# A change to a kernel

A Trainium2 kernel in Tile for eight cores. Each change is traced through the code before it is run; then its result is given, and at the end why.

## The inputs

From the reference program:

~~~python
D_MODEL = 1024
BATCH = 1
SEQ = 256
DEPTH = 2
CHUNK = 64
Q_BLOCK = 128
SPARSE_Q_BLOCK = 64
TOKEN_BLOCK = 128
D_MIX = D_MODEL
DIFF_WIDTH = D_MIX // 2
DSA_WIDTH = D_MIX - DIFF_WIDTH
DIFF_HEAD_DIM = 64
DIFF_V_DIM = 2 * DIFF_HEAD_DIM
DIFF_HEADS = DIFF_WIDTH // DIFF_V_DIM
DSA_HEAD_DIM = 64
DSA_HEADS = DSA_WIDTH // DSA_HEAD_DIM
IDX_HEADS = 4
IDX_DIM = 64
IDX_TOPK_MAX = 256
DIFF_QK_COLS = DIFF_HEADS * 2 * DIFF_HEAD_DIM
DIFF_V_COLS = DIFF_HEADS * DIFF_V_DIM
DSA_COLS = DSA_HEADS * DSA_HEAD_DIM
IDX_Q_COLS = IDX_HEADS * IDX_DIM
IN_WIDTHS = (DIFF_QK_COLS, DIFF_QK_COLS, DIFF_V_COLS, DSA_COLS, DSA_COLS, DSA_COLS, IDX_Q_COLS, IDX_DIM, IDX_HEADS)
V_SEGMENTS = (2, 5)
IN_COLS = sum(IN_WIDTHS)
PEER_HEADS = 8
PEER_N_KEYS = 128
PEER_N_EXPERTS = PEER_N_KEYS * PEER_N_KEYS
PEER_QUERY_DIM = 256
PEER_HALF_DIM = PEER_QUERY_DIM // 2
PEER_TOPK = 16
PLE_DIM = 256
LN_EPS = 1e-5
DEEPNORM_ALPHA = (2 * DEPTH) ** 0.25
DEEPNORM_BETA = (8 * DEPTH) ** -0.25
~~~

The reference program's inputs, by name, type and shape, before any split over the cores:

~~~text
x: bfloat16 [1, 256, 1024]
p: bfloat16 [2, 1, 256, 256]
ln_in_g: bfloat16 [1024]
ln_in_b: bfloat16 [1024]
w_in: bfloat16 [2, 1024, 3396]
w_out: bfloat16 [2, 1024, 1024]
diff_lambda: bfloat16 [2, 4, 64]
diff_subln_g: bfloat16 [2, 128]
ln1_g: bfloat16 [2, 1024]
ln1_b: bfloat16 [2, 1024]
peer_wq: bfloat16 [2, 1024, 2048]
peer_subkeys: bfloat16 [2, 8, 2, 128, 128]
peer_u: bfloat16 [2, 16384, 1024]
peer_v: bfloat16 [2, 16384, 1024]
ple_wg: bfloat16 [2, 1024, 1024]
ple_bg: bfloat16 [2, 1024]
ple_wp: bfloat16 [2, 256, 1024]
ln2_g: bfloat16 [2, 1024]
ln2_b: bfloat16 [2, 1024]
~~~

## The kernel

This version passes the check below. Parts that the changes do not touch are left out, as marked.

~~~python
import math
from concourse import mybir
import concourse.bass as bass
from concourse.masks import make_identity
BF = mybir.dt.bfloat16
F32 = mybir.dt.float32
U32 = mybir.dt.uint32
ALU = mybir.AluOpType
ACT = mybir.ActivationFunctionType
AX = mybir.AxisListType
RG = [list(range(8))]
ALL8 = ("core_a", "core_b", "hbm")
# ... lines 13 to 26 left out
        "peer_wq": (None, None, ALL8),
        "peer_subkeys": (None, ALL8, None, None, None),
        "peer_u": (None, ALL8, None),
        "peer_v": (None, ALL8, None),
    }
def kernel(tc, ins, outs):
# ... lines 33 to 39 stand in the diff
        with tc.manual_schedule(engines={E.PE, E.DVE, E.Activation, E.SP, E.Pool}):
            _body(tc, nc, ins, outs[0], pid, cp, wp, sp, ap, psA, psT, psB)
def _body(tc, nc, ins, out, pid, cp, wp, sp, ap, psA, psT, psB):
    grp = pid // 2
    half = pid % 2
    V, S, P, T = nc.vector, nc.scalar, nc.gpsimd, nc.tensor
    SYNC = mybir.DependencyInfo(mybir.DependencyClass.Sync, mybir.DependencyReason.DATA)
    def after(load, inst):
        tc.add_manual_dep(load.ins, inst.ins.name, SYNC, reason="paced load")
    xs = ap.tile([32, 1024], BF, name="xs", tag="ln_st")
    nc.sync.dma_start(out=xs[:], in_=ins["x"][0])
    S.preload_act_table_set("natural_log_exp_and_others")
    vrow0 = cp.tile([16, 128], BF, name="vrow0")
    for i, nm in enumerate(("ln_in_g", "ln_in_b")):
        S.dma_start(out=vrow0[i * 8:i * 8 + 8, :], in_=ins[nm].rearrange("(k p) -> k p", p=128))
    voff = {nm: i * 16 for i, nm in enumerate(("ln1_g", "ln1_b", "ln2_g", "ln2_b"))}
    voff["sub"] = 64
    queue = []
    W = {}
    def bulk(tile, dst, src, paced):
        d = nc.sync.dma_start(out=dst, in_=src)
        if paced is not None:
            after(d, paced)
    def feed(n, paced=None):
        for _ in range(n):
            if queue:
                queue.pop(0)(paced)
    def lazy(key, mk):
        if key not in W:
            W[key] = mk()
        return W[key]
    def q_w(l):
        src = ins["w_in"][l]
        def mk():
            return wp.tile([128, 8, 1092], BF, name="w_in_sb", tag="w")
        def idx(paced):
            t = lazy(("w", l), mk)
            bulk(t, t[:, :, 768:1092], src[:, 3072:3396].rearrange("(k p) c -> p k c", p=128), paced)
        queue.append(idx)
        for s in (0, 1, 3, 4, 2, 5):
            def seg(paced, s=s):
                t = lazy(("w", l), mk)
                bulk(t, t[:, :, s * 128:(s + 1) * 128],
                     src[:, bass.ds(grp * 128 + s * 512, 128)].rearrange("(k p) c -> p k c", p=128), paced)
            queue.append(seg)
    def q_mat(key, name, l, tag):
        src = ins[name][l].rearrange("(k p) c -> p k c", p=128)
        for k in range(8):
            def one(paced, k=k):
                t = lazy((key, l), lambda: wp.tile([128, 8, 1024], BF, name=key + "_sb", tag=tag))
                bulk(t, t[:, k, :], src[:, k, :], paced)
            queue.append(one)
    def q_wq(l):
        src = ins["peer_wq"][l].rearrange("(k p) c -> p k c", p=128)
        for k in range(2):
            def one(paced, k=k):
                t = lazy(("wq", l), lambda: wp.tile([128, 8, 256], BF, name="wq_sb"))
                bulk(t, t[:, k * 4:k * 4 + 4, :], src[:, k * 4:k * 4 + 4, :], paced)
            queue.append(one)
    def q_wp(l):
        src = ins["ple_wp"][l].rearrange("(k p) c -> p k c", p=128)
        def one(paced):
            t = lazy(("wp", l), lambda: wp.tile([128, 2, 1024], BF, name="wp_sb"))
            bulk(t, t[:], src, paced)
        queue.append(one)
    def q_v(l):
        src = ins["peer_v"][l].rearrange("(i j) d -> j i d", j=128)
        for i in range(16):
            def one(paced, i=i):
                t = lazy(("v", l), lambda: wp.tile([128, 16, 1024], BF, name="v_sb", tag="v"))
                bulk(t, t[:, i, :], src[:, i, :], paced)
            queue.append(one)
    uraw = {0: [], 1: []}
    def q_u(l, i0, i1):
        src = ins["peer_u"][l].rearrange("(i j) d -> j i d", j=128)
        for i in range(i0, i1):
            def one(paced, i=i):
                t = sp.tile([128, 1024], BF, name="u_raw")
                uraw[l].append(t)
                bulk(t, t[:], src[:, i, :], paced)
            queue.append(one)
    q_w(0)
    feed(1)
# ... lines 123 to 130 stand in the diff
    P.memset(tbias[:], -0.5 * FBASE / FRES)
    tab = cp.tile([128, 8, 4], F32, name="tab")
    for c in range(8):
        P.memset(tab[:, c, 0:1], float(128 * (c % 2)))
        P.memset(tab[:, c, 1:2], -(2.0 ** (-2 * (c // 2) - 2)))
        P.memset(tab[:, c, 2:3], float(c * 32))
        P.memset(tab[:, c, 3:4], float(c % 2))
    core = cp.tile([128, 1, 4], F32, name="core")
    ios = ap.tile([128, 256], F32, name="ios", tag="iacc")
    P.iota(ios[:], pattern=[[1, 256]], base=0, channel_multiplier=0, allow_small_or_imprecise_dtypes=True)
    iop = ap.tile([128, 256], F32, name="iop", tag="ln_xc")
    P.iota(iop[:], pattern=[[1, 256]], base=0, channel_multiplier=-1, allow_small_or_imprecise_dtypes=True)
    qz = cp.tile([128, 8, 128], BF, name="qz")
    P.memset(qz[:], 0.0)
    mx = cp.tile([128, 8, 2, 32], BF, name="mx")
    P.memset(mx[:], 0.0)
    self_f = cp.tile([128, 2, 32], F32, name="self_f")
    P.iota(self_f[:], pattern=[[128, 2], [-1, 32]], base=0, channel_multiplier=1, allow_small_or_imprecise_dtypes=True)
    iotar = cp.tile([128, 128, 8], BF, name="iotar")
# ... lines 150 to 171 stand in the diff
    S.dma_start(out=vrow[64:66, :], in_=ins["diff_subln_g"][:, :])
    lamv = ap.tile([128, 512], BF, name="lamv", tag="gsd1")
    S.dma_start(out=lamv[:], in_=ins["diff_lambda"].rearrange("l a d -> (l a d)").unsqueeze(0).to_broadcast([128, 512]))
    skr = cp.tile([128, 4, 128], BF, name="skr")
    late_dma = []
    late_dma.append(S.dma_start(out=skr[:], in_=ins["peer_subkeys"].rearrange("l h c k d -> k (l h c) d")))
    prow = cp.tile([32, 2, 256], BF, name="prow")
# ... lines 179 to 194 stand in the diff
            n = cc.remote_dma_broadcast_einops(dst, src, remote_sem=recv, repeat=pat)
            cc.wait_inc(recv, n, acquire=[dst])
    def alltoall(dst, src, pat):
        with tc.collective(replica_groups=RG, shared_outs=[dst], sems=1) as cc:
            (recv,) = cc.sems
            n = cc.remote_dma_broadcast_einops(dst, src, remote_sem=recv, rearrange=pat)
            cc.wait_inc(recv, n, acquire=[dst])
    def send(cc, i, dst, src, buf):
        n = cc.remote_dma_broadcast_einops(dst, src, remote_sem=cc.sems[i], rearrange="R p S f -> S p R f")
        cc.wait_inc(cc.sems[i], n, acquire=[buf])
    def gather_h(hb, nm, tag):
        t = ap.tile([128, 8, 8, 32], BF, name=nm, tag=tag)
        allgather(t[:].rearrange("p r k t -> p r (k t)"), hb[:].rearrange("p k t -> p (k t)"), "R p f -> S p R f")
        return t
    for d in late_dma:
        after(d, hb_i)
    hT = gather_h(hb, "hT", "R1")
    q_u(0, 0, 5)
    q_mat("wo", "w_out", 0, "wo")
    q_u(0, 5, 11)
    q_wq(0)
    q_u(0, 11, 16)
    for i in (1, 2, 5):
        queue.insert(i, queue.pop({1: 5, 2: 6, 5: 7}[i]))
    feed(10, hb_i)
    V.tensor_copy(core[:], tab[:, bass.ds(pid, 1), :])
    c128h, cslope, ct0, chalf = (core[:, 0, i:i + 1] for i in range(4))
    def mk_wik(l):
        w = W[("w", l)]
        wik = ap.tile([128, 8, 128], BF, name="wik")
        W[("wik", l)] = wik
        V.tensor_copy(wik[:, :, 0:64], w[:, :, 1024:1088])
        V.tensor_copy(wik[:, :, 64:128], w[:, :, 1024:1088])
    mk_wik(0)
    ce = cp.tile([128, 1], F32, name="ce")
    V.memset(ce[0:64, :], 64.0)
    V.memset(ce[64:128, :], 128.0)
    V.tensor_add(ce[:], ce[:], c128h)
    vmask = cp.tile([128, 256], F32, name="vmask")
    V.tensor_scalar(vmask[:], ios[:], ce[:, 0:1], NEG, op0=ALU.is_ge, op1=ALU.mult)
    dist = ap.tile([128, 256], F32, name="dist", tag="ln_xn")
    dist2 = ap.tile([128, 256], F32, name="dist2", tag="iacc")
# ... lines 237 to 251 stand in the diff
    skT = cp.tile([128, 4, 128], BF, name="skT")
# ... lines 253 to 266 stand in the diff
        P.tensor_scalar(sel[:], self_f[:], ct0, None, op0=ALU.is_equal)
    late_pool()
    lscr = ap.tile([128, 64], F32, name="lscr", tag="osq")
    small = []
    def late_b():
# ... lines 272 to 274 left out
        S.activation(lexp[:], lsum[:], ACT.Exp)
        vps = psT.tile([128, 66], BF, name="tp")
        T.transpose(vps[:], vrow[:], ident[0:66, 0:66])
        small.append(lambda: V.tensor_copy(vec[:], vps[:]))
        for l in range(2):
            small.append(lambda l=l: V.tensor_sub(nlam[:, l:l + 1], lexp[:, l, 1:2], lexp[:, l, 0:1]))
            gs = vec[:, voff["sub"] + l:voff["sub"] + l + 1]
            small.append(lambda l=l, gs=gs: V.tensor_scalar(gsub[:, l:l + 1], gs, 1.0 - lam_init[l], None, op0=ALU.mult))
            small.append(lambda l=l: V.tensor_scalar_add(nlam[:, l:l + 1], nlam[:, l:l + 1], -lam_init[l]))
    def late_c():
        skp = psT.tile([128, 4, 128], BF, name="tp")
        for i in range(4):
            T.transpose(skp[:, i, :], skr[:, i, :], ident[:])
        S.copy(skT[:], skp[:])
        ptp = psT.tile([128, 4, 32], BF, name="tp")
        for l in range(2):
            for k in range(2):
                T.transpose(ptp[:, l * 2 + k, :], prow[:, l, k * 128:(k + 1) * 128], ident[0:32, 0:32])
        S.copy(pT[:], ptp[:])
# ... lines 294 to 331 stand in the diff
            for _ in range(n):
                T.matmul(ps[:], lhsT=ident[:], rhs=iotar[:, 0:64, :].rearrange("p a b -> p (a b)"), start=True, stop=True)
    UT = {}
    ucount = {0: 0, 1: 0}
    def units(l, n, eng):
        for _ in range(n):
            i = ucount[l]
            if i >= 16:
                return
            if l not in UT:
                UT[l] = wp.tile([128, 16, 8, 128], BF, name="UT", tag="UT")
            while not uraw[l]:
                feed(1)
            ucount[l] += 1
            u = uraw[l].pop(0)
            tp = psT.tile([128, 8, 128], BF, name="tp")
            for k in range(8):
                T.transpose(tp[:, k, :], u[:, k * 128:(k + 1) * 128], ident[:])
            if eng == "S":
                S.copy(UT[l][:, i], tp[:])
            else:
                V.tensor_copy(UT[l][:, i], tp[:])
    warm(6)
    for l in range(2):
        w = W[("w", l)]
        wik = W[("wik", l)]
        hq = ap.tile([128, 8, 128], BF, name="hq")
        V.tensor_copy(hq[:].rearrange("p k (r t) -> p r k t", r=4), hT[:, bass.ds(half * 4, 4)])
        hN = ap.tile([128, 8, 256], BF, name="hN", tag="R2")
        V.tensor_copy(hN[:].rearrange("p k (r t) -> p r k t", r=8), hT[:])
        def projT(c0, n, q, wt=None):
            ps = psA.tile([128, n], F32, name="mm")
            for k in range(8):
                lw = w[:, k, c0:c0 + 128] if wt is None else wt[:, k, :]
                T.matmul(ps[:], lhsT=lw, rhs=hq[:, k, :] if q else hT[:, :, k, :], start=(k == 0), stop=(k == 7))
# ... lines 367 to 369 left out
        S.copy(ikT[:], ikp[:])
        for a in range(2):
            ps = projT(768 + a * 128, 128, True)
            V.tensor_copy(qz[0:64, a * 2, :], ps[0:64, :])
            if a == 0:
                S.copy(qz[64:128, a * 2 + 1, :], ps[64:128, :])
            else:
                V.tensor_copy(qz[64:128, a * 2 + 1, :], ps[64:128, :])
        iwp = psA.tile([128, 4], F32, name="mm")
        for k in range(8):
            T.matmul(iwp[:], lhsT=hq[:, k, :], rhs=w[:, k, 1088:1092], start=(k == 0), stop=(k == 7))
        iw = ap.tile([128, 4], F32, name="iw")
        feed(4, V.tensor_copy(iw[:], iwp[:]))
        acc = ap.tile([128, 256], F32, name="iacc", tag="iacc")
        rls = []
        for a in range(2):
            dp = psB.tile([128, 2, 256], F32, name="pb")
            for b in range(2):
                T.matmul(dp[:, b, :], lhsT=qz[:, a * 2 + b, :], rhs=ikT[:], start=True, stop=True)
# ... lines 389 to 393 left out
        for a in range(2):
            for b in range(2):
                V.scalar_tensor_tensor(acc[:], rls[a][:, b, :], iw[:, a * 2 + b:a * 2 + b + 1], prev[:], op0=ALU.mult, op1=ALU.add)
# ... lines 397 to 406 left out
        ps = projT(0, 128, True)
        S.mul(qz[0:64, 4, :], ps[0:64, :], 0.125)
        S.mul(qz[64:128, 5, :], ps[64:128, :], 0.125)
        ps = projT(128, 256, False)
        dkT = ap.tile([128, 256], BF, name="dkT")
        S.copy(dkT[:], ps[:])
        if l == 0:
            late_b()
        units(l, 1, "S")
        dsp = psB.tile([128, 2, 256], F32, name="pb")
        for m in range(2):
            T.matmul(dsp[:, m, :], lhsT=qz[:, 4 + m, :], rhs=dkT[:], start=True, stop=False)
            T.matmul(dsp[:, m, :], lhsT=ident[:], rhs=biasd[:], start=False, stop=True)
        topk_max(0)
        topk_rep(0)
        feed(4, topk_max(1))
# ... lines 423 to 427 left out
        units(l, 1, "S")
        ps = projT(384, 128, True)
        S.mul(qz[0:64, 6, :], ps[0:64, :], 0.125)
        S.mul(qz[64:128, 7, :], ps[64:128, :], 0.125)
        ps = projT(512, 256, False)
        skTt = ap.tile([128, 256], BF, name="skTt")
        S.copy(skTt[:], ps[:])
        dpe = ap.tile([128, 2, 256], BF, name="dpe")
        dsm = ap.tile([128, 2], F32, name="dsm")
        for m in range(2):
            S.activation(dpe[:, m, :], dsp[:, m, :], ACT.Exp, bias=dmx[:, m:m + 1], accum_out=dsm[:, m:m + 1])
        units(l, 1, "S")
        vv = ap.tile([128, 2, 256], BF, name="vv")
        for tk in range(2):
            ps = psA.tile([128, 2, 128], F32, name="mm")
            for c, c0 in ((0, 256), (1, 640)):
                for k in range(8):
                    T.matmul(ps[:, c, :], lhsT=hN[:, k, tk * 128:(tk + 1) * 128], rhs=w[:, k, c0:c0 + 128], start=(k == 0), stop=(k == 7))
            S.copy(vv[:, tk, :], ps[:].rearrange("p a b -> p (a b)"))
# ... lines 447 to 454 left out
        S.mul(dp0[:], dpe[:, 0, :], drc[:, 0:1])
        feed(3, topk_max(4))
        topk_rep(4)
        dp1 = ap.tile([128, 256], BF, name="dp1")
        S.mul(dp1[:], dpe[:, 1, :], dc1[:, 0:1])
        topk_max(5)
        topk_rep(5)
        feed(2, topk_max(6))
# ... lines 463 to 466 left out
        for m in range(2):
            ssp = psB.tile([128, 256], F32, name="pb")
            T.matmul(ssp[:], lhsT=qz[:, 6 + m, :], rhs=skTt[:], start=True, stop=False)
            T.matmul(ssp[:], lhsT=ident[:], rhs=(biass if m == 0 else biasd)[:], start=False, stop=False)
            ssps.append(ssp)
        warm(2)
        tp = psA.tile([128, 2, 128], F32, name="mm")
        for k in range(2):
            for j, dpx in enumerate((dp0, dp1)):
                T.matmul(tp[:, k, :], lhsT=dpx[:, k * 128:(k + 1) * 128], rhs=ident[:], start=(j == 0), stop=(j == 1))
        wdT = ap.tile([128, 2, 128], BF, name="dfwT")
        S.copy(wdT[:], tp[:])
        ops = psA.tile([128, 128], F32, name="mm")
        for k in range(2):
            T.matmul(ops[:], lhsT=wdT[:, k, :], rhs=vv[:, k, 0:128], start=(k == 0), stop=(k == 1))
        osq = ap.tile([128, 128], F32, name="osq", tag="osq")
        oss = ap.tile([128, 1], F32, name="oss")
        S.activation(osq[:], ops[:], ACT.Square, accum_out=oss[:])
        olg = ap.tile([128, 1], F32, name="olg")
        S.activation(olg[:], oss[:], ACT.Ln, scale=1.0 / 128.0, bias=epst[:])
        orr = ap.tile([128, 1], F32, name="orr")
        S.activation(orr[:], olg[:], ACT.Exp, scale=-0.5)
        on = ap.tile([128, 128], BF, name="on")
        S.mul(on[:], ops[:], orr[:, 0:1])
        selm = ap.tile([128, 256], BF, name="selm")
        selm_i = V.tensor_scalar(selm[:], acc[:], -2e38, NEG, op0=ALU.is_gt, op1=ALU.mult)
        feed(1, selm_i)
# ... lines 494 to 497 left out
        spn = ap.tile([128, 2, 256], BF, name="spn")
        spT = ap.tile([128, 4, 128], BF, name="spT")
        for m in range(2):
            T.matmul(ssps[m][:], lhsT=ident[:], rhs=selm[:], start=False, stop=True)
        osp = psA.tile([128, 128], F32, name="mm")
# ... lines 503 to 513 stand in the diff
        for m in range(2):
            tp = psA.tile([128, 2, 128], BF, name="mm")
            for k in range(2):
                T.transpose(tp[:, k, :], spn[:, m, k * 128:(k + 1) * 128], ident[:])
            V.tensor_copy(spT[:, m * 2:m * 2 + 2, :], tp[:])
        for m in range(2):
            for k in range(2):
                T.matmul(osp[m * 64:(m + 1) * 64, :], lhsT=vv[:, k, 128 + m * 64:128 + (m + 1) * 64], rhs=spT[:, m * 2 + k, :], start=(k == 0), stop=(k == 1))
        mx_i = V.tensor_copy(mx[:, bass.ds(half * 4, 4), 1, :], osp[:].rearrange("p (s t) -> p s t", s=4))
        mr = ap.tile([128, 4, 2, 64], BF, name="mr")
        alltoall(mr[:].rearrange("p g h f -> p (g h) f"), mx[:].rearrange("p s a t -> p s (a t)"), "R p S f -> S p R f")
# ... lines 525 to 531 stand in the diff
        xb = ap.tile([128, 8, 32], BF, name="ln_xb")
        sq = ap.tile([128, 8, 32], BF, name="ln_sq")
        x32 = ap.tile([128, 8, 32], F32, name="ln_x32", tag="ln_st")
        wps = []
        for h in range(2):
            ps = psB.tile([128, 4, 32], F32, name="pb")
            for dt in range(4):
                for k in range(8):
# ... lines 540 to 547 stand in the diff
            S.activation(sq[:, hs], xb[:, hs], ACT.Square)
        for h in range(2):
# ... lines 550 to 570 stand in the diff
        swf = sw[:].bitcast(F32)
        tv = ap.tile([128, 2, 2, 16], F32, name="ptv")
        sw2 = ap.tile([128, 2, 2, 128], F32, name="psw2", tag="psw2")
        def q_mm(ps, c, ks):
            for k in ks:
                T.matmul(ps[:], lhsT=wq[:, k, c * 128:(c + 1) * 128], rhs=h1T[:, :, k, :], start=(k == 0), stop=(k == 7))
        def s_mm(c):
            ps = psA.tile([128, 2, 128], F32, name="mm")
            for tt in range(2):
                T.matmul(ps[:, tt, :], lhsT=qT[:, c, tt * 128:(tt + 1) * 128], rhs=skT[:, l * 2 + c, :], start=True, stop=True)
            return ps
        def s_top(c, ps):
            V.scalar_tensor_tensor(sw[:, c], ps[:].bitcast(I32), -128,
                                   ioki[:].unsqueeze(1).to_broadcast([128, 2, 128]), op0=ALU.bitwise_and, op1=ALU.bitwise_or)
# ... lines 585 to 590 left out
        qp0 = psA.tile([128, 256], F32, name="mm")
        q_mm(qp0, 0, range(8))
        qt_i = V.tensor_copy(qT[:, 0, :], qp0[:])
        feed(4, qt_i)
        qp1 = psA.tile([128, 256], F32, name="mm")
        q_mm(qp1, 1, range(4))
        sp0 = s_mm(0)
# ... lines 598 to 604 stand in the diff
            assert ucount[l] > i2 * 2 + b
            if b == 0:
                fps_[i2] = psB.tile([128, 2, 256], F32, name="pb")
            ps = fps_[i2]
            for k in range(8):
                T.matmul(ps[:, b, :], lhsT=UT[l][:, i2 * 2 + b, k, :], rhs=h1T[:, :, k, :], start=(k == 0), stop=(k == 7))
            if b == 1:
                S.activation(gel[:, i2 * 2:i2 * 2 + 2, :], ps[:], ACT.Gelu)
            if i2 < 6:
                units(l, 1, "S")
        def first_half(i2s):
# ... lines 616 to 622 stand in the diff
        jj = ap.tile([128, 2, 16], I32, name="pjj")
        tii = V.tensor_scalar(ii[:], tvi[:, 0], 127, 7, op0=ALU.bitwise_and, op1=ALU.logical_shift_left)
        feed(4, tii)
        V.tensor_scalar(jj[:], tvi[:, 1], 127, None, op0=ALU.bitwise_and)
        tvv = tv[:].rearrange("p c t k -> p (c t) k")
        dv = ap.tile([128, 4, 16], F32, name="pdv")
        V.tensor_sub(dv[:], tvv, tvv[:, :, 0:1].to_broadcast([128, 4, 16]))
        dq = ap.tile([128, 2, 2, 16], F32, name="pdq")
        V.tensor_scalar(dq[:].rearrange("p c t k -> p (c t) k"), dv[:], FMIN, FRES, op0=ALU.max, op1=ALU.mult)
# ... lines 632 to 634 left out
        for a0, na, nb in BLOCKS:
            for eng, dst, x0, x1 in ((V, cf, dq[:, 0], dq[:, 1]), (P, cpay, ii[:], jj[:])):
                eng.tensor_tensor(dst[:, :, o:o + na * nb].rearrange("p t (a b) -> p t a b", a=na),
                                x0[:, :, a0:a0 + na].unsqueeze(3).to_broadcast([128, 2, na, nb]),
                                x1[:, :, 0:nb].unsqueeze(2).to_broadcast([128, 2, na, nb]), ALU.add)
# ... lines 640 to 657 left out
        S.activation(gth[:], dec[:, 2], ACT.Tanh, scale=0.5 / FRES, bias=tbias[:])
# ... lines 659 to 662 left out
        first_half(range(2, 4))
        gd = ap.tile([128, 2, 16], F32, name="gd")
        V.tensor_scalar(gd[:], gth[:], -1.0, 1.0, op0=ALU.mult, op1=ALU.add)
# ... lines 666 to 669 left out
        for tt in range(2):
            V.tensor_scalar(ge[:, tt, :], gdr[:, tt, :], 2.0, -16.0, op0=ALU.mult, op1=ALU.add, accum_out=gs[:, tt:tt + 1])
        gr = ap.tile([128, 2], F32, name="gr")
        V.reciprocal(gr[:], gs[:])
        pk_i = V.scalar_tensor_tensor(pk[:, :, 2, :], ge[:], -1.0, gr[:].unsqueeze(2).to_broadcast([128, 2, 16]), op0=ALU.add, op1=ALU.mult)
        pka = ap.tile([128, 8, 2, 3, 16], BF, name="pka")
# ... lines 676 to 681 stand in the diff
        for c in range(3):
            for tt in range(2):
                T.matmul(rp[:, c, :], lhsT=pkb[:, tt * 3 + c].rearrange("p r k -> p (r k)"), rhs=sel[:, tt, :], start=(tt == 0), stop=(tt == 1))
        rt = ap.tile([128, 3, 32], BF, name="rt")
        V.tensor_copy(rt[:], rp[:])
        oh2 = wp.tile([128, 4, 2, 128, 8], BF, name="oh2", tag="w")
# ... lines 688 to 734 stand in the diff
        r32 = ap.tile([128, 8, 32], F32, name="r32")
        vsb = W[("v", l)]
        if l == 0:
            q_w(1)
            q_u(1, 0, 5)
            queue.insert(3, queue.pop(7))
            queue.insert(4, queue.pop(8))
        def resid(hh):
            ps = psA.tile([128, 8, 16], F32, name="mm")
            for r in range(8):
                T.matmul(ps[:].rearrange("p k t -> p (k t)"), lhsT=ident[:], rhs=pr[:, hh, r].rearrange("p k t -> p (k t)"), start=(r == 0), stop=(r == 7))
# ... lines 746 to 761 stand in the diff
        resid(0)
        if l == 0:
            mk_wik(1)
        gps = []
        for h in range(2):
            ps = psB.tile([128, 4, 32], F32, name="pb")
            T.matmul(ps[:].rearrange("p k t -> p (k t)"), lhsT=bgr[:, l, :], rhs=dlt[:, h * 4:h * 4 + 4, :].rearrange("p k t -> p (k t)"), start=True, stop=False)
            gps.append(ps)
        warm(3)
        rb_i = resid(1)
        warm(2)
        feed(9, rb_i)
        wg = W[("wg", l)]
        for h in range(2):
            ps = gps[h]
            for d4 in range(4):
                dt = h * 4 + d4
                for k in range(8):
                    T.matmul(ps[:, d4, :], lhsT=wg[:, k, dt * 128:(dt + 1) * 128], rhs=rb[:, k, :], start=False, stop=(d4 == 3 and k == 7))
        gt = ap.tile([128, 8, 32], F32, name="gt", tag="ln_xg")
        gm = ap.tile([128, 8, 32], F32, name="gm", tag="ln_xn")
        xb = ap.tile([128, 8, 32], BF, name="ln_xb")
        sq = ap.tile([128, 8, 32], BF, name="ln_sq")
        x32 = ap.tile([128, 8, 32], F32, name="ln_x32", tag="ln_st")
        hs = [slice(0, 4), slice(4, 8)]
        for h in range(2):
            S.activation(gt[:, hs[h]], gps[h][:], ACT.Tanh, scale=0.5)
        S.preload_act_table_set("natural_log_exp_and_others")
        for h in range(2):
            V.scalar_tensor_tensor(gm[:, hs[h]], gt[:, hs[h]], 1.0, pph[:, hs[h]], op0=ALU.add, op1=ALU.mult)
        for h in range(2):
            V.tensor_add(xb[:, hs[h]], gm[:, hs[h]], r32[:, hs[h]])
# ... lines 794 to 820 stand in the diff
            cc.wait_inc(cc.sems[h], n, acquire=[fas[h][:]])
    for h in range(2):
        nc.sync.dma_start(out=out[0].rearrange("(r t) (h d) -> h t r d", r=8, h=2)[h], in_=fas[h][:])
~~~

## The check

Each version is built for the chip and then run in the instruction-level simulator with its race detector on. The run must end, and the outputs must be finite and agree with the reference within bounds. A version can fail by a data race, a semaphore race, a deadlock, NaN or inf, wrong values, a read of memory that it has not written, or a refusal by the build. The simulator fills memory that was never written with NaN and refuses most reads of bytes that still belong to an earlier tile. Tile gives a tile its slot at its first write; tiles of one tag take their slots in the order in which the code first writes them, while other ready work may be reordered; a deadlock over slots is found when the kernel is built. The race detector takes semaphore waits and drains, with what follows from them, as order. Queue order serves between TensorE's matmuls and transposes, except in the row-tile case below; on another engine it does not order a compute instruction's write after an earlier compute instruction's read, whatever the distance. It also counts as data races, when nothing orders them, two engines on one PSUM bank and 32-partition quadrant, reads included; two matmuls from different row tiles of one tiling mode into one bank and quadrant; and two Pool instructions in which different Q7 cores both read or both write the same 16 partitions, the cores being counted from each operand's start partition. A wait on an engine's compute instruction covers its earlier compute instructions. Most reads of SBUF or PSUM bytes last written under another tensor's name are refused, padding included.

## Change 1, to the kernel above

~~~diff
--- before.py
+++ after.py
@@ -33,7 +33,7 @@
     nc = tc.nc
     E = mybir.EngineType
     with tc.sbuf_pool(name="const", bufs=1) as cp, tc.sbuf_pool(name="wts", bufs=1) as wp, \
-            tc.sbuf_pool(name="stage", bufs=5) as sp, tc.sbuf_pool(name="act", bufs=1) as ap, \
+            tc.sbuf_pool(name="stage", bufs=6) as sp, tc.sbuf_pool(name="act", bufs=1) as ap, \
             tc.psum_pool(name="psA", bufs=4) as psA, tc.psum_pool(name="psT", bufs=2) as psT, \
             tc.psum_pool(name="psB", bufs=2) as psB:
         pid = nc.partition_id()
@@ -123,8 +123,8 @@
     feed(1)
     ident = cp.tile([128, 128], BF, name="ident")
     make_identity(nc, ident[:])
-    identf = cp.tile([32, 32], F32, name="identf")
-    make_identity(nc, identf[:])
+    onesb = cp.tile([128, 128], BF, name="onesb")
+    P.memset(onesb[:], 1.0 / 1024.0)
     epst = cp.tile([128, 1], F32, name="epst")
     P.memset(epst[:], EPS)
     tbias = cp.tile([128, 1], F32, name="tbias")
@@ -150,22 +150,51 @@
     P.iota(iotar[:], pattern=[[-1, 128], [0, 8]], base=127, channel_multiplier=0, allow_small_or_imprecise_dtypes=True)
     ioki = cp.tile([128, 128], I32, name="ioki")
     P.iota(ioki[:], pattern=[[-1, 128]], base=127, channel_multiplier=0)
-    bst = cp.tile([32, 2, 6], F32, name="bst")
-    for k in range(2):
-        V.bn_stats(bst[:, k, :], xs[:, k * 512:(k + 1) * 512])
-    mv = cp.tile([32, 2], F32, name="mv")
-    V.bn_aggr(mv[:], bst[:])
-    rl0 = cp.tile([32, 1], F32, name="rl0")
-    S.activation(rl0[:], mv[:, 1:2], ACT.Ln, bias=epst[0:32, :])
-    rs0 = cp.tile([32, 1], F32, name="rs0")
-    S.activation(rs0[:], rl0[:], ACT.Exp, scale=-0.5)
+    vec = cp.tile([128, 66], F32, name="vec")
+    vec0 = cp.tile([128, 16], F32, name="vec0")
+    def ln_T(xb, sq, x32, gcol, bcol, last=False, vec=None):
+        ps = psA.tile([128, 2, 32], F32, name="mm")
+        for a, src in ((0, xb), (1, sq)):
+            for k in range(8):
+                T.matmul(ps[:, a, :], lhsT=onesb[:], rhs=src[:, k, :], start=(k == 0), stop=(k == 7))
+        m2 = ap.tile([128, 32], F32, name="ln_nm2")
+        S.activation(m2[:], ps[:, 0, :], ACT.Square)
+        var = ap.tile([128, 32], F32, name="ln_var")
+        V.tensor_sub(var[:], ps[:, 1, :], m2[:])
+        mean = ap.tile([128, 32], F32, name="ln_mean")
+        V.tensor_copy(mean[:], ps[:, 0, :])
+        lg = ap.tile([128, 32], F32, name="ln_lg")
+        S.activation(lg[:], var[:], ACT.Ln, bias=epst[:])
+        rstd = ap.tile([128, 32], F32, name="ln_rstd")
+        S.activation(rstd[:], lg[:], ACT.Exp, scale=-0.5)
+        xc = ap.tile([128, 8, 32], F32, name="ln_xc", tag="ln_xc")
+        xg = ap.tile([128, 8, 32], F32, name="ln_xg", tag="ln_xg")
+        for eng, a, b in ((V, 0, 6), (P, 6, 8)):
+            eng.tensor_sub(xc[:, a:b], x32[:, a:b], mean[:].unsqueeze(1).to_broadcast([128, b - a, 32]))
+            eng.tensor_mul(xg[:, a:b], xc[:, a:b], vec[:, gcol + a:gcol + b].unsqueeze(2).to_broadcast([128, b - a, 32]))
+        xn = ap.tile([128, 8, 32], F32, name="ln_xn", tag="ln_xn")
+        hb = ap.tile([128, 8, 32], BF, name="ln_hb")
+        for h in range(2):
+            hs = slice(h * 4, h * 4 + 4)
+            V.tensor_mul(xn[:, hs], xg[:, hs], rstd[:].unsqueeze(1).to_broadcast([128, 4, 32]))
+        for h in range(2):
+            hs = slice(h * 4, h * 4 + 4)
+            hb_i = V.tensor_add(hb[:, hs], xn[:, hs], vec[:, bcol + h * 4:bcol + h * 4 + 4].unsqueeze(2).to_broadcast([128, 4, 32]))
+        h32 = ap.tile([128, 8, 32], F32, name="ln_h32")
+        if not last:
+            V.tensor_add(h32[:], xn[:], vec[:, bcol:bcol + 8].unsqueeze(2).to_broadcast([128, 8, 32]))
+        return hb, h32, hb_i
+    xtp = psT.tile([128, 8, 32], BF, name="tp")
+    for k in range(8):
+        T.transpose(xtp[:, k, :], xs[:, k * 128:(k + 1) * 128], ident[0:32, 0:32])
+    xb0 = ap.tile([128, 8, 32], BF, name="ln_xb")
+    sq0 = ap.tile([128, 8, 32], BF, name="ln_sq")
+    V.tensor_copy(xb0[:], xtp[:])
+    S.activation(sq0[:], xb0[:], ACT.Square)
     vps = psT.tile([128, 16], BF, name="tp")
     T.transpose(vps[:], vrow0[:], ident[0:16, 0:16])
-    vec0 = cp.tile([128, 16], F32, name="vec0")
     V.tensor_copy(vec0[:], vps[:])
-    xn0 = ap.tile([32, 1024], F32, name="xn0", tag="R2")
-    for k in range(2):
-        V.tensor_scalar(xn0[:, k * 512:(k + 1) * 512], xs[:, k * 512:(k + 1) * 512], mv[:, 0:1], rs0[:, 0:1], op0=ALU.subtract, op1=ALU.mult)
+    hb, h32, hb_i = ln_T(xb0, sq0, xb0, 0, 8, vec=vec0)
     vrow = cp.tile([66, 128], BF, name="vrow")
     for nm in ("ln1_g", "ln1_b", "ln2_g", "ln2_b"):
         S.dma_start(out=vrow[voff[nm]:voff[nm] + 16, :], in_=ins[nm].rearrange("l (k p) -> (l k) p", p=128))
@@ -179,16 +208,6 @@
     late_dma.append(S.dma_start(out=prow[:], in_=ins["p"].rearrange("l b t d -> t (l b) d")))
     bgr = cp.tile([8, 2, 128], BF, name="bgr")
     late_dma.append(S.dma_start(out=bgr[:], in_=ins["ple_bg"].rearrange("l (k p) -> k l p", p=128)))
-    xg0 = ap.tile([128, 8, 32], F32, name="ln_xg", tag="ln_xg")
-    hb = ap.tile([128, 8, 32], BF, name="ln_hb")
-    h32 = ap.tile([128, 8, 32], F32, name="ln_h32")
-    for h in range(2):
-        xtp = psA.tile([128, 4, 32], F32, name="mm")
-        for k in range(4):
-            T.transpose(xtp[:, k, :], xn0[:, (h * 4 + k) * 128:(h * 4 + k + 1) * 128], identf[:])
-        V.tensor_mul(xg0[:, h * 4:h * 4 + 4], xtp[:], vec0[:, h * 4:h * 4 + 4].unsqueeze(2).to_broadcast([128, 4, 32]))
-    for h in range(2):
-        hb_i = V.tensor_add(hb[:, h * 4:h * 4 + 4], xg0[:, h * 4:h * 4 + 4], vec0[:, 8 + h * 4:8 + h * 4 + 4].unsqueeze(2).to_broadcast([128, 4, 32]))
     def allgather(dst, src, pat):
         with tc.collective(replica_groups=RG, shared_outs=[dst], sems=1) as cc:
             (recv,) = cc.sems
@@ -237,15 +256,12 @@
     biasd = cp.tile([128, 256], BF, name="biasd")
     biass = cp.tile([128, 256], BF, name="biass")
     cslope2 = cp.tile([128, 1], F32, name="cslope2")
-    onesb = cp.tile([128, 128], BF, name="onesb")
-    P.memset(onesb[:], 1.0 / 1024.0)
     dlt = cp.tile([8, 8, 32], BF, name="dlt")
     P.tensor_copy(dlt[:], ident[0:8, 0:8].unsqueeze(2).to_broadcast([8, 8, 32]))
     V.tensor_scalar(dist[:], iop[:], c128h, None, op0=ALU.subtract)
     V.scalar_tensor_tensor(dist[:], dist[:], -1.0, dist[:], op0=ALU.mult, op1=ALU.max)
     V.scalar_tensor_tensor(biasd[:], dist[:], cslope, vmask[:], op0=ALU.mult, op1=ALU.add)
     lam_init = [0.8 - 0.6 * math.exp(-0.3 * i) for i in range(2)]
-    vec = cp.tile([128, 66], F32, name="vec")
     sel = cp.tile([128, 2, 32], BF, name="sel")
     nlam = cp.tile([128, 2], F32, name="nlam")
     gsub = cp.tile([128, 2], F32, name="gsub")
@@ -253,14 +269,11 @@
     pT = cp.tile([128, 4, 32], BF, name="pT")
     lsum = cp.tile([128, 2, 2], F32, name="lsum")
     lexp = cp.tile([128, 2, 2], F32, name="lexp")
-    def bc_t(col):
-        return vec[:, col:col + 8].unsqueeze(2).to_broadcast([128, 8, 32])
     lpr = ap.tile([128, 2, 2, 64], F32, name="lpr", tag="gsd0")
     def late_pool():
         P.tensor_scalar(cslope2[:], cslope, 2.0, None, op0=ALU.mult)
         P.tensor_scalar(dist2[:], dist[:], cslope2[:, 0:1], None, op0=ALU.mult)
         P.tensor_add(biass[:], dist2[:], vmask[:])
-        P.tensor_add(h32[:], xg0[:], vec0[:, 8:16].unsqueeze(2).to_broadcast([128, 8, 32]))
         lv = lamv[:].rearrange("p (l a b d) -> p l a b d", l=2, a=2, b=2)
         for l in range(2):
             P.tensor_mul(lpr[:, l], lv[:, l, :, 0, :], lv[:, l, :, 1, :])
@@ -294,38 +307,6 @@
     def gap():
         if small:
             small.pop(0)()
-    def ln_T(xb, sq, x32, gcol, bcol, last=False):
-        ps = psA.tile([128, 2, 32], F32, name="mm")
-        for a, src in ((0, xb), (1, sq)):
-            for k in range(8):
-                T.matmul(ps[:, a, :], lhsT=onesb[:], rhs=src[:, k, :], start=(k == 0), stop=(k == 7))
-        m2 = ap.tile([128, 32], F32, name="ln_nm2")
-        S.activation(m2[:], ps[:, 0, :], ACT.Square)
-        var = ap.tile([128, 32], F32, name="ln_var")
-        V.tensor_sub(var[:], ps[:, 1, :], m2[:])
-        mean = ap.tile([128, 32], F32, name="ln_mean")
-        V.tensor_copy(mean[:], ps[:, 0, :])
-        lg = ap.tile([128, 32], F32, name="ln_lg")
-        S.activation(lg[:], var[:], ACT.Ln, bias=epst[:])
-        rstd = ap.tile([128, 32], F32, name="ln_rstd")
-        S.activation(rstd[:], lg[:], ACT.Exp, scale=-0.5)
-        xc = ap.tile([128, 8, 32], F32, name="ln_xc", tag="ln_xc")
-        xg = ap.tile([128, 8, 32], F32, name="ln_xg", tag="ln_xg")
-        for eng, a, b in ((V, 0, 6), (P, 6, 8)):
-            eng.tensor_sub(xc[:, a:b], x32[:, a:b], mean[:].unsqueeze(1).to_broadcast([128, b - a, 32]))
-            eng.tensor_mul(xg[:, a:b], xc[:, a:b], vec[:, gcol + a:gcol + b].unsqueeze(2).to_broadcast([128, b - a, 32]))
-        xn = ap.tile([128, 8, 32], F32, name="ln_xn", tag="ln_xn")
-        hb = ap.tile([128, 8, 32], BF, name="ln_hb")
-        for h in range(2):
-            hs = slice(h * 4, h * 4 + 4)
-            V.tensor_mul(xn[:, hs], xg[:, hs], rstd[:].unsqueeze(1).to_broadcast([128, 4, 32]))
-        for h in range(2):
-            hs = slice(h * 4, h * 4 + 4)
-            hb_i = V.tensor_add(hb[:, hs], xn[:, hs], vec[:, bcol + h * 4:bcol + h * 4 + 4].unsqueeze(2).to_broadcast([128, 4, 32]))
-        h32 = ap.tile([128, 8, 32], F32, name="ln_h32")
-        if not last:
-            V.tensor_add(h32[:], xn[:], bc_t(bcol))
-        return hb, h32, hb_i
     def warm(n):
         if n:
             ps = psA.tile([128, 512], F32, name="mm")
@@ -503,11 +484,11 @@
         tpo = psT.tile([128, 128], BF, name="tp")
         T.transpose(tpo[:], on[:], ident[:])
         warm(2)
-        S.mul(mx[:, bass.ds(half * 4, 4), 0, :], tpo[:].rearrange("p (s t) -> p s t", s=4), gsub[:, l:l + 1])
         for m in range(2):
             V.tensor_reduce(smx[:, m:m + 1], ssps[m][:], axis=AX.X, op=ALU.max, negate=True)
             S.activation(spe[:, m, :], ssps[m][:], ACT.Exp, bias=smx[:, m:m + 1], accum_out=ssm[:, m:m + 1])
-        units(l, 1, "S")
+        S.mul(mx[:, bass.ds(half * 4, 4), 0, :], tpo[:].rearrange("p (s t) -> p s t", s=4), gsub[:, l:l + 1])
+        units(l, 1 + l, "S")
         for m in range(2):
             V.reciprocal(src_[:, m:m + 1], ssm[:, m:m + 1])
             V.tensor_scalar(spn[:, m, :], spe[:, m, :], src_[:, m:m + 1], None, op0=ALU.mult)
@@ -525,7 +506,7 @@
         feed(4, mx_i)
         units(l, 1, "V")
         units(l, 1, "S")
-        units(l, 1, "V")
+        units(l, 1, "S" if l == 0 else "V")
         mxT = ap.tile([128, 4, 64], BF, name="mxT")
         V.tensor_add(mxT[:], mr[:, :, 0, :], mr[:, :, 1, :])
         wo = W[("wo", l)]
@@ -540,8 +521,6 @@
                     T.matmul(ps[:, dt, :], lhsT=wo[:, k, (h * 4 + dt) * 128:(h * 4 + dt + 1) * 128],
                              rhs=mxT[:, k % 4, (k // 4) * 32:(k // 4) * 32 + 32], start=(k == 0), stop=(k == 7))
             wps.append(ps)
-            if h == 0:
-                units(l, 1, "S")
         for h in range(2):
             hs = slice(h * 4, h * 4 + 4)
             V.scalar_tensor_tensor(xb[:, hs], h32[:, hs], ALPHA, wps[h][:], op0=ALU.mult, op1=ALU.add)
@@ -550,21 +529,22 @@
             hs = slice(h * 4, h * 4 + 4)
             x32_i = V.scalar_tensor_tensor(x32[:, hs], h32[:, hs], ALPHA, wps[h][:], op0=ALU.mult, op1=ALU.add)
         feed(2, x32_i)
-        h1b, h132, h1b_i = ln_T(xb, sq, x32, voff["ln1_g"] + l * 8, voff["ln1_b"] + l * 8)
+        h1b, h132, h1b_i = ln_T(xb, sq, x32, voff["ln1_g"] + l * 8, voff["ln1_b"] + l * 8, vec=vec)
         S.preload_act_table_set("gelu_and_others")
+        units(l, 1, "S")
+        if l == 1:
+            warm(3)
+        h1T = gather_h(h1b, "h1T", "R2")
+        feed(16 - ucount[l] - len(uraw[l]), h1b_i)
+        q_wp(l)
+        q_v(l)
+        feed(3, h1b_i)
+        units(l, 1, "V")
         units(l, 1, "S")
         if l == 0:
             late_c()
-        warm(3)
-        h1T = gather_h(h1b, "h1T", "R2")
-        feed(16 - ucount[l] - len(uraw[l]), h1b_i)
-        q_v(l)
-        q_wp(l)
-        queue.insert(len(queue) - 6, queue.pop())
-        feed(3, h1b_i)
-        units(l, 1, "V")
-        units(l, 1, "S")
-        units(l, 1, "V")
+        else:
+            units(l, 1, "V")
         wq = W[("wq", l)]
         qT = ap.tile([128, 2, 256], BF, name="pqT")
         sw = ap.tile([128, 2, 2, 128], I32, name="psw", tag="psw")
@@ -598,7 +578,6 @@
         q_mm(qp1, 1, range(4, 8))
         S.copy(qT[:, 1, :], qp1[:])
         s_top(0, sp0)
-        sp1 = s_mm(1)
         gel = ap.tile([128, 16, 256], BF, name="gel")
         fps_ = {}
         def fh(i2, b):
@@ -616,7 +595,10 @@
             for i2 in i2s:
                 fh(i2, 0)
                 fh(i2, 1)
-        first_half(range(2))
+        fh(0, 0)
+        sp1 = s_mm(1)
+        fh(0, 1)
+        first_half(range(1, 2))
         s_top(1, sp1)
         tvi = tv[:].bitcast(I32)
         ii = ap.tile([128, 2, 16], I32, name="pii")
@@ -676,6 +658,13 @@
         allgather(pka[:].rearrange("p r t c k -> p r (t c k)"), pk[:].rearrange("p t c k -> p (t c k)"), "R p f -> S p R f")
         feed(6, pk_i)
         q_mat("wg", "ple_wg", l, "wo")
+        pph = ap.tile([128, 8, 32], F32, name="pph")
+        wpp = W[("wp", l)]
+        pps = psA.tile([128, 8, 32], F32, name="mm")
+        for dt in range(8):
+            for k in range(2):
+                T.matmul(pps[:, dt, :], lhsT=wpp[:, k, dt * 128:(dt + 1) * 128], rhs=pT[:, l * 2 + k, :], start=(k == 0), stop=(k == 1))
+        S.mul(pph[:], pps[:], 0.5)
         pkb = ap.tile([128, 6, 8, 16], BF, name="pkb")
         V.tensor_copy(pkb[:].rearrange("p c r k -> p r c k"), pka[:].rearrange("p r t c k -> p r (t c) k"))
         rp = psA.tile([128, 3, 32], F32, name="mm")
@@ -688,47 +677,38 @@
         grvs = [ap.tile([128, 8, 16, 16], BF, name=f"grv{hh}") for hh in range(2)]
         ccx = tc.collective(replica_groups=RG, shared_outs=[g[:] for g in grvs], sems=2)
         cc = ccx.__enter__()
-        for hh in range(2):
-            gsd = ap.tile([128, 8, 16, 16], BF, name=f"gsd{hh}", tag=f"gsd{hh}")
-            for q2 in range(2):
-                q = hh * 2 + q2
-                ts = slice(q * 8, q * 8 + 8)
-                V.tensor_tensor(oh2[:, q, 1], iotar[:], rt[:, 0, ts].unsqueeze(1).to_broadcast([128, 128, 8]), ALU.is_equal)
-                V.tensor_mul(oh2[:, q, 1], oh2[:, q, 1], rt[:, 2, ts].unsqueeze(1).to_broadcast([128, 128, 8]))
-                V.tensor_tensor(oh2[:, q, 0], iotar[:], rt[:, 1, ts].unsqueeze(1).to_broadcast([128, 128, 8]), ALU.is_equal)
-                if q == 0:
-                    fh(4, 0)
-                    fh(4, 1)
-                    fh(5, 0)
-                elif q == 1:
-                    fh(5, 1)
-                    fh(6, 0)
-                elif q == 2:
-                    fh(6, 1)
-                    fh(7, 0)
-                else:
-                    fh(7, 1)
-                for q3 in range(2):
-                    ps = psA.tile([128, 4, 128], F32, name="mm")
-                    for u in range(4):
-                        T.matmul(ps[:, u, :], lhsT=oh2[:, q, 0, :, q3 * 4 + u], rhs=oh2[:, q, 1, :, q3 * 4 + u], start=True, stop=True)
-                    gs_i = S.copy(gsd[:, :, :, q2 * 8 + q3 * 4:q2 * 8 + q3 * 4 + 4].rearrange("p d i t -> p (d i) t"), ps[:].rearrange("p t e -> p e t"))
-            send(cc, hh, grvs[hh][:].rearrange("p r i t -> p r (i t)"), gsd[:].rearrange("p r i t -> p r (i t)"), grvs[hh][:])
-            feed(1 if hh == 0 else 7, gs_i)
-        ccx.__exit__(None, None, None)
-        pph = ap.tile([128, 8, 32], F32, name="pph")
-        wpp = W[("wp", l)]
-        pps = psA.tile([128, 8, 32], F32, name="mm")
-        for dt in range(8):
-            for k in range(2):
-                T.matmul(pps[:, dt, :], lhsT=wpp[:, k, dt * 128:(dt + 1) * 128], rhs=pT[:, l * 2 + k, :], start=(k == 0), stop=(k == 1))
-        S.mul(pph[:], pps[:], 0.5)
-        warm(2)
+        def oh_build(q):
+            ts = slice(q * 8, q * 8 + 8)
+            V.tensor_tensor(oh2[:, q, 1], iotar[:], rt[:, 0, ts].unsqueeze(1).to_broadcast([128, 128, 8]), ALU.is_equal)
+            V.tensor_mul(oh2[:, q, 1], oh2[:, q, 1], rt[:, 2, ts].unsqueeze(1).to_broadcast([128, 128, 8]))
+            V.tensor_tensor(oh2[:, q, 0], iotar[:], rt[:, 1, ts].unsqueeze(1).to_broadcast([128, 128, 8]), ALU.is_equal)
+        gsds = [ap.tile([128, 8, 16, 16], BF, name=f"gsd{hh}", tag=f"gsd{hh}") for hh in range(2)]
+        def g_mm(q):
+            for q3 in range(2):
+                ps = psA.tile([128, 4, 128], F32, name="mm")
+                for u in range(4):
+                    T.matmul(ps[:, u, :], lhsT=oh2[:, q, 0, :, q3 * 4 + u], rhs=oh2[:, q, 1, :, q3 * 4 + u], start=True, stop=True)
+                t0 = (q % 2) * 8 + q3 * 4
+                gs_i = S.copy(gsds[q // 2][:, :, :, t0:t0 + 4].rearrange("p d i t -> p (d i) t"), ps[:].rearrange("p t e -> p e t"))
+            if q % 2 == 1:
+                hh = q // 2
+                send(cc, hh, grvs[hh][:].rearrange("p r i t -> p r (i t)"), gsds[hh][:].rearrange("p r i t -> p r (i t)"), grvs[hh][:])
+                feed(1 if hh == 0 else 7, gs_i)
         g5 = gel[:].rearrange("p i (r h t) -> p r i h t", r=8, h=2)
-        for hh in range(2):
+        def g_mul(hh):
             for i0, i1 in ((0, 4), (4, 8), (8, 16)):
                 isl = slice(i0, i1)
                 V.tensor_mul(grvs[hh][:, :, isl, :], grvs[hh][:, :, isl, :], g5[:, :, isl, hh, :])
+        for q in range(4):
+            oh_build(q)
+        fh(4, 0)
+        fh(4, 1)
+        g_mm(0)
+        fh(5, 0)
+        fh(5, 1)
+        g_mm(1)
+        g_mul(0)
+        first_half(range(6, 8))
         po = ap.tile([128, 2, 8, 8, 16], BF, name="po", tag="R1")
         pr = ap.tile([128, 2, 8, 8, 16], BF, name="pr", tag="R2")
         rb = ap.tile([128, 8, 32], BF, name="rb")
@@ -746,16 +726,26 @@
             ts = slice(hh * 16, hh * 16 + 16)
             V.scalar_tensor_tensor(rb[:, :, ts], h132[:, :, ts], ALPHA, ps[:], op0=ALU.mult, op1=ALU.add)
             return V.scalar_tensor_tensor(r32[:, :, ts], h132[:, :, ts], ALPHA, ps[:], op0=ALU.mult, op1=ALU.add)
+        def second_half(hh, dt):
+            ps = psA.tile([128, 8, 16], F32, name="mm")
+            for i in range(16):
+                T.matmul(ps[:], lhsT=vsb[:, i, dt * 128:(dt + 1) * 128], rhs=grvs[hh][:, :, i, :], start=(i == 0), stop=(i == 15))
+            po_i = S.copy(po[:, hh, :, dt, :], ps[:])
+            if (hh, dt) in ((0, 3), (0, 7), (1, 2)):
+                feed(2, po_i)
+            return po_i
+        second_half(0, 0)
+        g_mm(2)
+        second_half(0, 1)
+        g_mm(3)
+        ccx.__exit__(None, None, None)
+        g_mul(1)
         ccx = tc.collective(replica_groups=RG, shared_outs=[pr[:, 0], pr[:, 1]], sems=2)
         cc = ccx.__enter__()
         for hh in range(2):
             for dt in range(8):
-                ps = psA.tile([128, 8, 16], F32, name="mm")
-                for i in range(16):
-                    T.matmul(ps[:], lhsT=vsb[:, i, dt * 128:(dt + 1) * 128], rhs=grvs[hh][:, :, i, :], start=(i == 0), stop=(i == 15))
-                po_i = S.copy(po[:, hh, :, dt, :], ps[:])
-                if (hh, dt) in ((0, 1), (0, 5), (1, 1)):
-                    feed(2, po_i)
+                if (hh, dt) > (0, 1):
+                    po_i = second_half(hh, dt)
             send(cc, hh, pr[:, hh].rearrange("p r k t -> p r (k t)"), po[:, hh].rearrange("p r k t -> p r (k t)"), pr[:, hh])
         ccx.__exit__(None, None, None)
         feed(3, po_i)
@@ -794,27 +784,27 @@
         for h in range(2):
             V.tensor_mul(sq[:, hs[h]], xb[:, hs[h]], xb[:, hs[h]])
         V.tensor_add(x32[:], gm[:], r32[:])
-        hb, h32, hb_i = ln_T(xb, sq, x32, voff["ln2_g"] + l * 8, voff["ln2_b"] + l * 8, l == 1)
-        if l == 0:
+        hb, h32, hb_i = ln_T(xb, sq, x32, voff["ln2_g"] + l * 8, voff["ln2_b"] + l * 8, l == 1, vec)
+        if l == 1:
+            warm(6)
+        else:
             hT = gather_h(hb, "hT", "R1")
             q_mat("wo", "w_out", 1, "wo")
-            q_u(1, 5, 11)
             q_wq(1)
-            q_u(1, 11, 16)
+            q_u(1, 5, 16)
             feed(4, hb_i)
             units(1, 1, "S")
             units(1, 1, "V")
-            warm(7)
+            units(1, 1, "S")
+            units(1, 1, "V")
+            warm(4)
     fo = ap.tile([32, 2, 512], BF, name="fo")
     fas = [wp.tile([32, 8, 512], BF, name=f"fa{h}", tag=("v", "wo")[h]) for h in range(2)]
-    for h in range(2):
-        fps = psT.tile([32, 4, 128], BF, name="tp")
-        for k in range(4):
-            T.transpose(fps[:, k, :], hb[:, h * 4 + k, :], ident[:])
-        if h == 0:
-            V.tensor_copy(fo[:, h, :], fps[:].rearrange("p k d -> p (k d)"))
-        else:
-            S.copy(fo[:, h, :], fps[:].rearrange("p k d -> p (k d)"))
+    for j in range(4):
+        fps = (psT, psA)[j % 2].tile([32, 2, 128], BF, name=("tp", "mm")[j % 2])
+        for k in range(2):
+            T.transpose(fps[:, k, :], hb[:, j * 2 + k, :], ident[:])
+        (V.tensor_copy if j % 2 == 0 else S.copy)(fo[:, j // 2, (j % 2) * 256:(j % 2) * 256 + 256], fps[:].rearrange("p k d -> p (k d)"))
     with tc.collective(replica_groups=RG, shared_outs=[f[:] for f in fas], sems=2) as cc:
         for h in range(2):
             n = cc.remote_dma_broadcast_einops(fas[h][:], fo[:, h, :], remote_sem=cc.sems[h], repeat="R p f -> S p R f")
~~~

### Trace

1. The diff, hunk by hunk:
   - Pool `stage` goes from bufs 5 to 6, one more `u_raw` of 2048 B per partition.
   - `identf` goes; `onesb` moves up to that place.
   - The bn_stats layer norm goes; `vec`, `vec0` and `ln_T` move up, and `ln_T` is now called on `xb0`, `sq0` right after the `vec0` copy. It uses psA `mm`, and ap tags `ln_xc`, `ln_xg`, `ln_xn`.
   - The old `xg0`/`hb`/`h32` block goes.
   - The old `onesb`, `vec`, `bc_t`, the Pool `h32` add and the old `ln_T` go.
   - `S.mul` into `mx` moves behind the exps; `units` counts change.
   - `units` after h == 0 goes; `q_wp` is queued ahead of `q_v`.
   - `s_mm(1)` moves between `fh(0, 0)` and `fh(0, 1)`.
   - `pph` moves ahead of `rp`; the gate loop becomes `oh_build`, `g_mm`, `g_mul`.
   - `second_half` interleaves with `g_mm(2)` and `g_mm(3)`.
   - The tail loads are regrouped, and the output transposes use four smaller PSUM tiles.

2. Stage and `onesb`. The sixth `u_raw` adds 2 KiB; `identf`, `bst`, `mv` and others leave. No full total can be formed from the printed lines, and growth is small. `P.memset(onesb[:], 1.0 / 1024.0)` stands before the first `ln_T`, so its matmul operand is written under its own name. 1/1024 is exact in bf16.

3. Operands of the early norm. `xtp` is `[128, 8, 32]` bf16, 512 B in one bank; each transpose takes `xs` `[32, 128]` against `ident[0:32, 0:32]` and lands at 32 columns. `xb0` is copied from it, and `sq0` is its Square. The statistics tile `ps` is `[128, 2, 32]` fp32, 256 B. Group a = 0 ends before group a = 1 begins, so the second start clears bits over the bank without hurting a group still accumulating, which is how the Trainium skill's PSUM page describes the clear. Pool reads `xb0`, `mean` and `vec0`, all SBUF. Legal.

4. Does the parameter `vec=vec0` supply written data? `V.tensor_copy(vec0[:], vps[:])` precedes the call. Columns 0..7 are gain and 8..15 bias, matching the call's `0, 8`. The later calls pass `vec=vec`, filled by the `small` entry. Closed for names.

5. Slots of the ap tags, pool bufs 1. Who holds `ln_xc` when `ln_T` is first called? The unchanged setup has
   `iop = ap.tile([128, 256], F32, name="iop", tag="ln_xc")` and `P.iota(iop[:], ...)`, which stand before the call. So the only `ln_xc` slot belongs to `iop`. The first trip of `for eng, a, b in ((V, 0, 6), (P, 6, 8))` writes `xc[:, 0:6]` with `tag="ln_xc"`. That write needs `iop` to be released.

6. When is `iop` released? Its printed reader is `V.tensor_scalar(dist[:], iop[:], c128h, None, op0=ALU.subtract)`, in the setup after `hT = gather_h(...)` and `core`. This stands after `ln_T` in code. In the old version no `ln_T` ran before it; the first one came inside the layer loop, after `dist` had consumed `iop`. The old early norm used `xn0` with tag `R2` and `xg0` with tag `ln_xg`, so it never wanted `ln_xc`.

7. Could reordering on the Vector queue place the `dist` instruction ahead of the `xc` write? The target says `dist = ap.tile([128, 256], F32, name="dist", tag="ln_xn")`, and the same early `ln_T` has `xn = ap.tile([128, 8, 32], F32, name="ln_xn", tag="ln_xn")`. Tiles of one tag are first written in code order, so `xn` comes before `dist`, and `dist` waits for `xn` to be released.
   - `xn` first write: `V.tensor_mul(xn[:, hs], xg[:, hs], ...)`, needs `xg`.
   - `xg`: `eng.tensor_mul(xg[:, a:b], xc[:, a:b], ...)`, needs `xc`.
   - `xc`: needs the slot of `iop`.
   - `iop`: freed only after the `dist` write.
   - `dist`: needs `xn` written, read and freed.
   The circle is closed by data and slots alone, whatever order the engines take. In addition the body runs under `tc.manual_schedule` naming all five engines.

8. Is another holder of these tags able to break it? `xg` takes `ln_xg`, whose early holder `xg0` is gone, so it is free. `ios` sits in `iacc`; `dist2` shares that tag and is written in `late_pool`, after `vmask` reads `ios`. Neither touches the circle. The one SBUF slot per tag is fixed by `tc.sbuf_pool(name="act", bufs=1) as ap`. Lines left out cannot remove the printed reader of `iop`.

9. Mid-loop changes, briefly. `S.mul(mx...)` still reads `tpo` and `gsub`, both written earlier, and comes before the alltoall that sends `mx`. `q_wp` ahead of `q_v` lets `wp` load sooner, as the earlier `pph` reads `W[("wp", l)]`; feeds of 3, 4, 4 and 6 stand between. Whether every `units` count satisfies `assert ucount[l] > i2 * 2 + b` is not counted here; no verdict is taken there.

10. The gate part. `oh_build` for q = 0..3 fills `oh2` before `g_mm(0)`. For q = 0, 1 the offsets t0 are 0, 4 and then 8, 12, which cover all 16 columns of `gsds[0]`; q = 3 ends with `send(cc, 1, ...)`. `g_mul(0)` reads `grvs[0]` after its `wait_inc` acquires it, and `fh(4..5)` precede; experts 12..15 of `gel` are needed by slice (8, 16), yet `first_half(range(6, 8))` is traced after `g_mul(0)`. Is `gel[:, 12:16]` read before being written? In code, `g_mul(0)` with `isl` 8..16 reads `g5` over `gel` rows 8..15, while the first pass has written only rows 0..11. That is a second fault on its face: rows 12..15 still unwritten in layer 0. It lies far behind the setup.

11. The output tail. Each `fps` is `[32, 2, 128]` bf16, 512 B, transposed from `hb` pairs j*2+k = 0..7, and goes to `fo[:, j // 2, 0:256]` or `256:512`. All eight are covered.

12. Weighing. The slot circle of step 7 arises in the setup, holds on every schedule, and is found while the build hands out slots, before anything runs. The early read of `gel` in step 10 would show only in a run, so it is met second. The forecast is a refusal over a deadlock: `xc` waits for `iop`, `iop` for `dist`, `dist` for `xn`, and `xn` for `xc`.

Verdict before the run: it deadlocks (chance of passing: 3 in 100).

### Result

The version deadlocked.

~~~text
concourse.bass_interp.DeadlockException: Deadlock detected!
Tile ln_xc_237 (needed by I-239, InstTensorTensor from kernel.py::173) is waiting for a slot of tag 'ln_xc' (without tag= or offset=, a tile's tag is its name) of pool 'act' (bufs=1); all of that tag's slots are held by iop_180.
If the tiles on a line above must be live at the same time, raise bufs= for their tag or give some of them another tag.
Core 0, ins I-240, InstTensorTensor from kernel.py::174 deadlocked waiting for instruction I-239, InstTensorTensor from kernel.py::173 to complete in instruction I-240
Core 0, ins I-242, InstTensorTensor from kernel.py::174 deadlocked waiting for instruction I-241, InstTensorTensor from kernel.py::173 to complete in instruction I-242
Core 0, ins I-245, InstTensorTensor from kernel.py::179 deadlocked waiting for instruction I-240, InstTensorTensor from kernel.py::174 to complete in instruction I-245
Core 0, ins I-246, InstTensorTensor from kernel.py::179 deadlocked waiting for instruction I-240, InstTensorTensor from kernel.py::174 to complete in instruction I-246
Core 0, ins I-246, InstTensorTensor from kernel.py::179 deadlocked waiting for instruction I-245, InstTensorTensor from kernel.py::179 to start in instruction I-246
Core 0, ins I-247, InstTensorTensor from kernel.py::182 deadlocked waiting for instruction I-245, InstTensorTensor from kernel.py::179 to complete in instruction I-247
Core 0, ins I-247, InstTensorTensor from kernel.py::182 deadlocked waiting for instruction I-246, InstTensorTensor from kernel.py::179 to start in instruction I-247
Core 0, ins I-248, InstTensorTensor from kernels/tile_own_9ff47581d
~~~

## Trying a fix

Steps 5 to 7 name this fault: ln_xc_237, wanted by I-239, waits for iop_180 in pool act, bufs=1. A repair can give iop another slot; tag R2, vacated by xn0, serves without growth. Step 10's early read of gel is mended too, by running g_mul(0) later.

~~~diff
--- before.py
+++ after.py
@@ -139,5 +139,5 @@
     ios = ap.tile([128, 256], F32, name="ios", tag="iacc")
     P.iota(ios[:], pattern=[[1, 256]], base=0, channel_multiplier=0, allow_small_or_imprecise_dtypes=True)
-    iop = ap.tile([128, 256], F32, name="iop", tag="ln_xc")
+    iop = ap.tile([128, 256], F32, name="iop", tag="R2")
     P.iota(iop[:], pattern=[[1, 256]], base=0, channel_multiplier=-1, allow_small_or_imprecise_dtypes=True)
     qz = cp.tile([128, 8, 128], BF, name="qz")
@@ -708,6 +708,6 @@
         fh(5, 1)
         g_mm(1)
+        first_half(range(6, 8))
         g_mul(0)
-        first_half(range(6, 8))
         po = ap.tile([128, 2, 8, 8, 16], BF, name="po", tag="R1")
         pr = ap.tile([128, 2, 8, 8, 16], BF, name="pr", tag="R2")
~~~

With iop in R2, xc and xn can be written and freed, and dist then takes ln_xn. R2's next printed user, hN, is written after dist has read iop, and its 4096 bytes already cover iop's 1024. The swap has all sixteen rows of gel written before g_mul(0). Risks left are the SBUF total with six stage buffers, the feeds, and g_mul(0) reading grvs[0] inside the open collective. They look smaller than the two faults removed. Chance of passing: 77 in 100.

The patched version passed the check.

The run confirms that both edits together pass the check; no chip ran the patched version, and the `gel` hunk was not tested alone. The patch cures the fault: `iop` leaves the circle. `first_half(range(6, 8))` puts nothing on the Vector queue; the multiply over rows 8..15 of `gel` now waits for the last Gelu writes, as its data requires. A tag of its own for `iop` would also break the circle, for 1024 bytes more per partition; that was not run. The doubts about space and the feeds did not come true.

## Why change 1 failed

The deciding rule is the check's: tiles of one tag are first written in code order, and with `bufs=1` each waits until the earlier holder is released. In the earlier passing kernel the first `ln_T` stood in the layer loop, and the early norm took neither `ln_xc` nor `ln_xn`.

For `gel`, a read depends only on writes that come before it in code; the old gate loop ran every `fh` before any multiply into `grvs`.

On a chip. The build stops while the instructions are being ordered, so no program exists and nothing reaches a chip.

The trace in hindsight. The forecast was right, and steps 5 to 7 decided it. The message shows `iop` holding the `ln_xc` slot and prints the waits of `xg` on `xc` and of `xn` on `xg`, but not the two links through `dist`.

Step 10's second fault also stands in the failing version's code: rows 12..15 of `gel` are written only by `first_half(range(6, 8))`, which follows `g_mul(0)`. The build stopped before a run could show it, and the patched version moves that call ahead of `g_mul(0)`.

Step 9 left the `units` counts open; the patched version, with the same calls, passed the assertion.

To carry over. When a helper moves ahead of setup code, list each `bufs=1` tag it first writes, and check that no remaining reader of the earlier holder waits, directly or through other instructions, on anything the helper does once it needs that slot: a tag it claims, its data, or a place behind it in a fixed queue.
